# A change to a kernel

A Trainium2 kernel in Tile for eight cores. Each change is traced through the code before it is run; then its result is given, and at the end why.

## The inputs

From the reference program:

~~~python
D_MODEL = 2048
BATCH = 1
SEQ = 256
DEPTH = 2
N_META = 16
BLOCK = 128
WINDOW = 128
META_PAD = BLOCK - N_META
HEAD_DIM = 64
N_Q_HEADS = 16
N_KV_HEADS = 4
Q_PER_KV = N_Q_HEADS // N_KV_HEADS
ATTN_WIDTH = N_Q_HEADS * HEAD_DIM
KV_WIDTH = N_KV_HEADS * HEAD_DIM
SSM_WIDTH = D_MODEL // 2
SSM_GROUP = 16
SSM_GROUPS = SSM_WIDTH // SSM_GROUP
SSM_STATE = 64
DT_MIN = 1e-3
DT_MAX = 1e-1
D_FF = 4 * D_MODEL
N_BUCKETS = 32
MAX_DISTANCE = 128
DN_ALPHA = (2 * DEPTH) ** 0.25
DN_BETA = (8 * DEPTH) ** -0.25
LN_EPS = 1e-5
NEG_INF = -1e30
IN_WIDTH = ATTN_WIDTH + 2 * KV_WIDTH + SSM_WIDTH + 2 * D_MODEL
SPLITS = [ATTN_WIDTH, ATTN_WIDTH + KV_WIDTH, ATTN_WIDTH + 2 * KV_WIDTH,
          ATTN_WIDTH + 2 * KV_WIDTH + SSM_WIDTH]
kernel_name = 'hybrid_s5_swa_gated_deepnorm'
~~~

The reference program's inputs, by name, type and shape, before any split over the cores:

~~~text
x: bfloat16 [1, 256, 2048]
meta_tokens: bfloat16 [16, 2048]
ln_emb_g: bfloat16 [2048]
ln_emb_b: bfloat16 [2048]
rel_bias: bfloat16 [32, 16]
in_proj: bfloat16 [2, 2048, 6656]
gate_b: bfloat16 [2, 4096]
attn_sinks: bfloat16 [2, 16]
ssm_lambda_re: bfloat16 [2, 64, 64]
ssm_lambda_im: bfloat16 [2, 64, 64]
ssm_log_step: bfloat16 [2, 64]
ssm_b_re: bfloat16 [2, 64, 64, 16]
ssm_b_im: bfloat16 [2, 64, 64, 16]
ssm_c_re: bfloat16 [2, 64, 16, 64]
ssm_c_im: bfloat16 [2, 64, 16, 64]
ssm_d: bfloat16 [2, 64, 16]
ssm_w_glu: bfloat16 [2, 1024, 1024]
w_attn_up: bfloat16 [2, 1024, 2048]
w_ssm_up: bfloat16 [2, 1024, 2048]
w_out: bfloat16 [2, 2048, 2048]
ln_mix_g: bfloat16 [2, 2048]
ln_mix_b: bfloat16 [2, 2048]
w_mlp_up: bfloat16 [2, 2048, 8192]
w_mlp_down: bfloat16 [2, 8192, 2048]
ln_mlp_g: bfloat16 [2, 2048]
ln_mlp_b: bfloat16 [2, 2048]
~~~

## The kernel

This version passes the check below. Parts that the changes do not touch are left out, as marked.

~~~python
import math
import numpy as np
import concourse.bass as bass
from concourse import mybir
BF = mybir.dt.bfloat16
F32 = mybir.dt.float32
ALU = mybir.AluOpType
ACT = mybir.ActivationFunctionType
AX = mybir.AxisListType
ALL8 = ("core_a", "core_b", "hbm")
GROUPS = [list(range(8))]
ALPHA = 4.0 ** 0.25
LN_EPS = 1e-5
NEG = -1e30
MAGIC = 12582912.0
TWO_PI = 2.0 * math.pi
WTAB = 383 + 287
def input_shard_spec():
    return {
        "rel_bias": (None, ALL8),
        "attn_sinks": (None, ALL8),
        "ssm_lambda_re": (None, ALL8, None),
# ... lines 23 to 36 left out
NT = 145
def _sel():
    t = np.zeros((6, 2, 128), np.float32)
    t[4:6, 0, :] = 1.0
    t[0:2, 1, :] = 1.0
    return t
def _pairsum():
    t = np.zeros((16, 2), np.float32)
    t[0::2, 0] = 1.0
    t[1::2, 1] = 1.0
    return t
def _bucket(n):
    n = np.maximum(n, 0)
    nf = np.maximum(n, 1).astype(np.float32)
    large = 16 + (np.log(nf / np.float32(16)) / np.float32(math.log(8.0)) * np.float32(16)).astype(np.int32)
    large = np.minimum(large, 31)
    return np.where(n < 16, n, large)
def _one_hot():
    t = np.zeros((33, WTAB), np.float32)
    for j in range(383):
        d = 255 - j
        t[_bucket(np.array(d)) if 0 <= d < 128 else 32, j] = 1.0
    for j in range(287):
        d = 271 - j
        t[_bucket(np.array(d)) if d >= 0 else 32, 383 + j] = 1.0
    return t
class Half:
    def __init__(self, tag, base, n):
        self.tag, self.base, self.n = tag, base, n
        self.meta = tag == "A"
def kernel(tc, ins, outs):
    nc = tc.nc
    V, S, P, T = nc.vector, nc.scalar, nc.gpsimd, nc.tensor
    out = outs[0]
    HA, HB = Half("A", 0, 144), Half("B", 144, 128)
    HALVES = (HA, HB)
    from contextlib import ExitStack
    with ExitStack() as es:
# ... lines 75 to 80 left out
        def sb(shape, dt, name, tag=None, bufs=1):
            return ap_.tile(shape, dt, name=name, tag=tag or name, bufs=bufs)
        def bank(name="mm", bufs=4):
            return pp.tile([128, 512], F32, name=name, tag=name, bufs=bufs)
        def bank16(name="tr", bufs=2):
            return pp.tile([128, 1024], BF, name=name, tag=name, bufs=bufs)
# ... lines 87 to 96 left out
        ident = cp.tile([128, 128], BF, name="ident")
        vecs = cp.tile([128, 128], BF, name="vecs")
        prow = cp.tile([32, 128], BF, name="prow")
        lsr = cp.tile([8, 2], BF, name="lsr")
        drow = cp.tile([2, 128], BF, name="drow")
        def vload(eng, nm, r0, sl):
            src = ins[nm][sl]
            if len(src.shape) == 2:
                v = src.rearrange("l (k p) -> (l k) p", p=128)
            else:
                v = src.rearrange("(k p) -> k p", p=128)
            eng.dma_start(vecs[r0:r0 + v.shape[0], :], v)
        V.memset(prow[:], 0.0)
        nc.sync.dma_start(xa[:], ins["x"][0, 0:128, :])
        S.dma_start(xm[:], ins["meta_tokens"][:, :])
        P.dma_start(ident[:], id_dram[:])
        S.dma_start(prow[0:8, :], ins["ssm_lambda_re"][:, :, :].rearrange("l (j g) n -> (l j) (g n)", g=2))
        S.dma_start(prow[8:16, :], ins["ssm_lambda_im"][:, :, :].rearrange("l (j g) n -> (l j) (g n)", g=2))
        S.dma_start(lsr[:], ins["ssm_log_step"][:, :].rearrange("l (j g) -> (l j) g", g=2))
        vload(nc.sync, "ln_emb_g", 0, slice(None))
        vload(nc.sync, "ln_emb_b", 16, slice(None))
        bnat = cp.tile([128, 2, 2, 4, 16], BF, name="bnat")
        cnat = cp.tile([128, 2, 2, 2, 64], BF, name="cnat")
        for l in range(2):
            for c, bn in enumerate(("ssm_b_re", "ssm_b_im")):
                P.dma_start(bnat[:, c, l, :, :], ins[bn][l, :, :, :].rearrange("(j g) n p -> (g n) j p", g=2))
            if l == 0:
                for c, cn in enumerate(("ssm_c_re", "ssm_c_im")):
                    P.dma_start(cnat[:, :, c, 0, :], ins[cn][:, :, :, :].rearrange("l g p n -> (g p) l n"))
                P.dma_start(drow[:], ins["ssm_d"][:, :, :].rearrange("l g p -> l (g p)"))
        relb = cp.tile([33, 2], BF, name="relb")
        ohf = cp.tile([33, WTAB], BF, name="ohf")
        sinkt = cp.tile([128, 2, 2], BF, name="sinkt")
        sel = cp.tile([6, 2, 128], BF, name="sel")
        prs = cp.tile([16, 2], F32, name="prs")
        V.memset(relb[32:33, :], NEG)
        def late_loads():
            P.dma_start(relb[0:32, :], ins["rel_bias"][:, :])
            P.dma_start(ohf[:], oh_dram[:])
            P.dma_start(sinkt[:], ins["attn_sinks"][:, :].rearrange("l h -> (l h)").partition_broadcast(128))
            P.dma_start(sel[:], sel_dram[:])
            P.dma_start(prs[:], prs_dram[:])
        wz = cp.tile([128, 128], BF, name="wz")
        V.memset(wz[:], 0.0)
        dup = cp.tile([64, 128], BF, name="dup")
        eo = cp.tile([128, 3], BF, name="eo")
        mhalf = cp.tile([128, 4], F32, name="mhalf")
        V.memset(mhalf[:], -0.5)
        iot = cp.tile([128, NT], F32, name="iot")
        P.iota(iot[:], pattern=[[1, NT]], base=0, channel_multiplier=0, allow_small_or_imprecise_dtypes=True)
        V.memset(eo[:], 0.0)
        V.memset(eo[:, 1:2], 1.0 / 2048)
        gb_last = []
        W = {}
        NW = 22
        inflight = []
        DEPTH = 3
        def paced(out_, in_):
            d = nc.sync.dma_start(out_, in_)
            if len(inflight) >= DEPTH:
                tc.add_manual_dep(d.ins, inflight[-DEPTH].ins.name,
                                  mybir.DependencyInfo(mybir.DependencyClass.Sync, mybir.DependencyReason.DATA), reason="pace")
            inflight.append(d)
        def wload(l, t, src):
            for i in range(2):
                m = t.shape[1] // 2
                paced(t[:, i * m:(i + 1) * m, :], src[:, i * m:(i + 1) * m, :])
        def wtile(name):
            return wp.tile([128, 2048], BF, name=name, tag="w", bufs=NW)
        def load_in(l):
            ip = ins["in_proj"]
            for nm in ("u", "q", "kv"):
                t = wtile(f"w{nm}{l}")[:].rearrange("p (k c) -> p k c", c=128)
                for c in range(2):
                    rows, ks = slice(c * 1024, c * 1024 + 1024), slice(c * 8, c * 8 + 8)
                    if nm != "kv":
                        o = (1536 if nm == "u" else 0) + pid * 128
# ... lines 174 to 178 left out
                W[nm, l] = t
                if l == 0 and nm == "q":
                    nc.sync.dma_start(xb[:], ins["x"][0, 128:256, :])
            for s in range(2):
# ... lines 183 to 186 left out
        def load_mid(l):
            t = wtile(f"wglu{l}")[:, 0:1024].rearrange("p (k c) -> p k c", c=128)
            wload(l, t, ins["ssm_w_glu"][l, :, :].rearrange("(k p) c -> p k c", p=128))
            W["glu", l] = t
            for nm, src in (("au", "w_attn_up"), ("su", "w_ssm_up")):
                t = wtile(f"w{nm}{l}")[:].rearrange("p (k c) -> p k c", c=256)
                wload(l, t, ins[src][l, :, :].rearrange("(k p) c -> p k c", p=128))
                W[nm, l] = t
            for c in range(2):
                t = wtile(f"wo{c}{l}")[:].rearrange("p (k c) -> p k c", c=256)
                wload(l, t, ins["w_out"][l, c * 1024:c * 1024 + 1024, :].rearrange("(k p) c -> p k c", p=128))
                W["out", l, c] = t
        def load_up(l):
            for c in range(8):
                t = wtile(f"wup{c}{l}")[:].rearrange("p (k c) -> p k c", c=1024)
                wload(l, t, ins["w_mlp_up"][l, c * 256:c * 256 + 256, :].rearrange("(k p) c -> p k c", p=128))
                W["up", l, c] = t
        def load_dn(l):
            for c in range(8):
                t = wtile(f"wdn{c}{l}")[:].rearrange("p (k c) -> p k c", c=256)
                wload(l, t, ins["w_mlp_down"][l, :, c * 256:c * 256 + 256].rearrange("(k p) c -> p k c", p=128))
                W["dn", l, c] = t
        load_in(0)
        gbs = ins["gate_b"][:, :].rearrange("l (s c) -> (l s) c", s=2)
        for a in range(2):
            nc.sync.dma_start(prow[16 + 4 * a:20 + 4 * a, :], gbs[:, bass.ds(pid * 256 + 128 * a, 128)])
        vload(nc.sync, "ln_mix_g", 32, slice(None))
        vload(nc.sync, "ln_mix_b", 64, slice(None))
        vload(nc.sync, "ln_mlp_g", 96, (0, slice(None)))
        vload(nc.sync, "ln_mlp_b", 112, (0, slice(None)))
        load_mid(0)
        load_up(0)
        lsb = cp.tile([8, 2, 64], BF, name="lsb")
        par = cp.tile([128, 40], F32, name="par")
        vecE = cp.tile([128, 2, 16], F32, name="vecE")
        def early_params():
            V.tensor_copy(lsb[:], lsr[:].unsqueeze(2).to_broadcast([8, 2, 64]))
            pps = bank16()
            T.transpose(pps[:, 0:16], prow[0:16, :], ident[0:16, 0:16])
            T.transpose(pps[:, 32:40], lsb[:].rearrange("p a b -> p (a b)"), ident[0:8, 0:8])
            T.transpose(pps[:, 64:96], vecs[0:32, :], ident[0:32, 0:32])
            V.tensor_copy(par[:, 0:16], pps[:, 0:16])
            V.tensor_copy(par[:, 32:40], pps[:, 32:40])
            V.tensor_copy(vecE[:].rearrange("p a b -> p (a b)"), pps[:, 64:96])
            V.tensor_copy(dup[:, 0:64], ident[0:64, 0:64])
            V.tensor_copy(dup[:, 64:128], ident[0:64, 0:64])
        vecT = cp.tile([128, 8, 16], F32, name="vecT")
        own = cp.tile([128, 8, 2], F32, name="own")
        aown = cp.tile([128, 8, 2], F32, name="aown")
        gbh = cp.tile([128, 8], F32, name="gbh")
        def late_params():
            vp = bank16()
            T.transpose(vp[:, 0:128], vecs[:], ident[:])
            T.transpose(vp[:, 128:160], prow[:], ident[0:32, 0:32])
            V.tensor_copy(vecT[:].rearrange("p a b -> p (a b)"), vp[:, 0:128])
            V.tensor_copy(par[:, 16:24], vp[:, 144:152])
            V.tensor_copy(own[:], vecT[:, :, bass.ds(pid_v * 2, 2)])
            V.tensor_scalar(aown[:], own[:], ALPHA, None, op0=ALU.mult)
            V.tensor_scalar(gbh[:], par[:, 16:24], 0.5, None, op0=ALU.mult)
        LNV = {("mix", 0): (2, 4), ("mix", 1): (3, 5), ("mlp", 0): (6, 7)}
        hT, R, ah, gah, vown = {}, {}, {}, {}, {}
        def rstd_of(var, rows):
            ve = sb([128, 1], F32, "bnve", bufs=2)
            V.tensor_scalar(ve[0:rows, :], var, LN_EPS, None, op0=ALU.add)
            rs = sb([128, 1], F32, "bnrs", bufs=3)
            P.tensor_tensor(rs[0:rows, :], ve[0:rows, :], mhalf[0:rows, 0:1], ALU.pow)
            return rs
        def tok_stats(xt):
            st_ = sb([128, 4, 6], F32, "bnst", bufs=2)
            for c in range(4):
                V.bn_stats(st_[:, c, :], xt[:, c * 512:(c + 1) * 512])
            mv = sb([128, 2], F32, "bnmv", bufs=2)
            V.bn_aggr(mv[:], st_[:])
            return mv, rstd_of(mv[:, 1:2], 128)
        def tok_norm(xt, xn, mv, rs):
            for c in range(2):
                sl = slice(c * 1024, c * 1024 + 1024)
                V.tensor_scalar(xn[:, sl], xt[:, sl], mv[:, 0:1], rs[:], op0=ALU.subtract, op1=ALU.mult)
        def meta_sum(s, i, xt, xn):
            S.activation(xn[:], xt[:], ACT.Square if i else ACT.Copy, accum_out=s[:, i:i + 1])
        def warm(k):
            ps = bank("sc", 2)
            for i in range(k):
                T.matmul(ps[:, 0:128], wz[:], wz[:], start=True, stop=True)
        def meta_stats(s):
            m = sb([16, 4], F32, "mm4")
            V.tensor_scalar(m[:, 0:2], s[:], 1.0 / 2048, None, op0=ALU.mult)
            V.tensor_tensor(m[:, 2:3], m[:, 0:1], m[:, 0:1], ALU.mult)
            V.tensor_tensor(m[:, 1:2], m[:, 1:2], m[:, 2:3], ALU.subtract)
            rs = rstd_of(m[:, 1:2], 16)
            return m, rs
        def meta_norm(m, rs, xt, xn):
            V.scalar_tensor_tensor(m[:, 3:4], m[:, 0:1], -1.0, rs[0:16, :], op0=ALU.mult, op1=ALU.mult)
            S.activation(xn[:, 0:1024], xt[:, 0:1024], ACT.Identity, bias=m[:, 3:4], scale=rs[0:16, :])
            V.tensor_scalar(xn[:, 1024:2048], xt[:, 1024:2048], rs[0:16, :], m[:, 3:4], op0=ALU.mult, op1=ALU.add)
        def embed_T(h, xn, xmn=None):
            ht = sb([128, 16, h.n], BF, f"hT{h.tag}", tag=f"hR{h.tag}")
            o = 16 if h.meta else 0
            pss = []
            for k in range(16):
                if k % 4 == 0:
                    pss.append(bank16("mm", 4))
                b = (k % 4) * h.n + o
                T.transpose(pss[-1][:, b:b + 128], xn[:, k * 128:(k + 1) * 128], ident[:])
            for k in range(16):
                b = (k % 4) * h.n
                if h.meta:
                    T.transpose(pss[k // 4][:, b:b + 16], xmn[:, k * 128:(k + 1) * 128], ident[0:16, 0:16])
            for k in range(16):
                b = (k % 4) * h.n
# ... lines 297 to 299 left out
                else:
                    S.activation(ht[:, k, :], src, ACT.Identity, bias=vecE[:, 1, k:k + 1], scale=vecE[:, 0, k:k + 1])
            hT[h.tag] = ht
        def own_embed(h):
            t = sb([128, 2, h.n], F32, f"ah{h.tag}")
            V.tensor_scalar(t[:], hT[h.tag][:, bass.ds(pid_v * 2, 2), :], ALPHA, None, op0=ALU.mult)
            ah[h.tag] = t
            g_own(h, ("mix", 0))
        def g_own(h, key):
            gi = LNV[key][0]
            t = sb([128, 2, h.n], F32, f"gah{h.tag}")
            for a in range(2):
                V.tensor_scalar(t[:, a, :], ah[h.tag][:, a, :], own[:, gi, a:a + 1], None, op0=ALU.mult)
            gah[h.tag] = t
        lr, li, ls = par[:, 0:8], par[:, 8:16], par[:, 32:40]
        def t8(name):
            return cp.tile([128, 8], F32, name=name)
        def ts(o, a, s1, s2, op0, op1=None):
            if op1 is None:
                V.tensor_scalar(o, a, s1, None, op0=op0)
            else:
                V.tensor_scalar(o, a, s1, s2, op0=op0, op1=op1)
        def rnd(o, a):
            ts(o, a, MAGIC, MAGIC, ALU.add, ALU.subtract)
        dt8, th, kk, phi, dec, ang, ar, ai = (t8(n) for n in ("dt8", "th", "kk", "phi", "dec", "ang", "ar", "ai"))
        tmp1, tmp2, den, zr, zi, nr = (t8(n) for n in ("tmp1", "tmp2", "den", "zr", "zi", "nr"))
        SC = 6.283185
        C1 = 6.28125
        ang2 = cp.tile([128, 2, 8], F32, name="ang2")
        sc2 = cp.tile([128, 2, 8], F32, name="sc2")
        def chain1():
            V.tensor_tensor(den[:], lr, lr, ALU.mult)
            V.tensor_tensor(tmp2[:], li, li, ALU.mult)
            V.tensor_tensor(den[:], den[:], tmp2[:], ALU.add)
            V.reciprocal(den[:], den[:])
            V.tensor_tensor(tmp1[:], lr, dt8[:], ALU.mult)
            S.activation(dec[:], tmp1[:], ACT.Exp)
            V.tensor_tensor(th[:], li, dt8[:], ALU.mult)
            ts(kk[:], th[:], 1.0 / TWO_PI, None, ALU.mult)
# ... lines 339 to 346 left out
        def chain2():
            V.tensor_tensor(ai[:], sc2[:, 0, :], dec[:], ALU.mult)
            V.tensor_tensor(ar[:], sc2[:, 1, :], dec[:], ALU.mult)
            ts(nr[:], ar[:], 1.0, None, ALU.subtract)
            V.tensor_tensor(zr[:], nr[:], lr, ALU.mult)
            V.tensor_tensor(tmp1[:], ai[:], li, ALU.mult)
            V.tensor_tensor(zr[:], zr[:], tmp1[:], ALU.add)
            V.tensor_tensor(zr[:], zr[:], den[:], ALU.mult)
            V.tensor_tensor(zi[:], ai[:], lr, ALU.mult)
            V.tensor_tensor(tmp2[:], nr[:], li, ALU.mult)
            V.tensor_tensor(zi[:], zi[:], tmp2[:], ALU.subtract)
            V.tensor_tensor(zi[:], zi[:], den[:], ALU.mult)
        hpi = cp.tile([128, 2], F32, name="hpi")
        V.memset(hpi[:, 0:1], SC * 0.25)
        V.memset(hpi[:, 1:2], 0.0)
        TAB = {}
        def table_arg(l, nm, eng):
# ... lines 364 to 368 left out
            eng.tensor_scalar(r[:], base[:], sh, MAGIC, op0=ALU.add, op1=ALU.add)
            if eng is V:
                V.scalar_tensor_tensor(r[:], r[:], -MAGIC, base[:], op0=ALU.add, op1=ALU.subtract)
            else:
# ... lines 373 to 375 left out
        def table_sin(l, nm, r):
            i = 0 if nm == "c" else 1
            t = cp.tile([128, 4, NT], BF, name=f"tab{nm}{l}")
            S.activation(t[:], r[:], ACT.Sin, bias=hpi[:, i:i + 1], scale=-SC)
            TAB[nm, l] = t
        SB_, SC_, SD_ = {}, {}, {}
        BDT, CDT = {}, {}
        for l in range(2):
            BDT[l] = cp.tile([128, 2, 4, 128], BF, name=f"bt{l}")
            CDT[l] = cp.tile([128, 3, 4, 2, 16], BF, name=f"cd{l}")
        def ssm_zero():
            for l in range(2):
                P.memset(BDT[l][:], 0.0)
                V.memset(CDT[l][:], 0.0)
        def ssm_b(l):
            zrl = zr[:, 4 * l:4 * l + 4].unsqueeze(2).to_broadcast([128, 4, 16])
            zil = zi[:, 4 * l:4 * l + 4].unsqueeze(2).to_broadcast([128, 4, 16])
            m = [sb([128, 4, 16], F32, f"bm{i}") for i in range(4)]
            V.tensor_tensor(m[0][:], bnat[:, 0, l], zrl, ALU.mult)
            V.tensor_tensor(m[1][:], bnat[:, 1, l], zil, ALU.mult)
            V.tensor_tensor(m[2][:], bnat[:, 1, l], zrl, ALU.mult)
            V.tensor_tensor(m[3][:], bnat[:, 0, l], zil, ALU.mult)
            bd = sb([128, 2, 4, 2, 16], BF, "bd")
            V.memset(bd[:], 0.0)
            for c, (x, y, op) in enumerate(((0, 1, ALU.subtract), (2, 3, ALU.add))):
                for g in range(2):
                    r = slice(64 * g, 64 * g + 64)
                    V.tensor_tensor(bd[r, c, :, g, :], m[x][r], m[y][r], op)
            bt = BDT[l]
            ps = bank16()
            for c in range(2):
                T.transpose(ps[:, c * 128:(c + 1) * 128], bd[:, c].rearrange("p a b d -> p (a b d)"), ident[:])
            for j in range(4):
                r = slice(32 * j, 32 * j + 32)
                V.tensor_copy(bt[r, :, j, :], ps[r, 0:256].rearrange("p (c x) -> p c x", c=2))
            SB_[l] = bt
        def ssm_c(l):
            cd = CDT[l]
            S.copy(cnat[:, l, :, 1, :], cnat[:, l, :, 0, :])
            ps = bank16()
            for c in range(2):
                T.transpose(ps[:, c * 128:(c + 1) * 128], cnat[:, l, c].rearrange("p a b -> p (a b)"), ident[:])
            for o, c, sg in ((0, 0, 1.0), (1, 0, -1.0), (2, 1, -1.0)):
                sv = ps[:, c * 128:(c + 1) * 128].rearrange("p (j g w) -> p j g w", g=2, w=16)
                for g in range(2):
                    r = slice(64 * g, 64 * g + 64)
                    S.mul(cd[r, o, :, g, :], sv[r, :, g, :], sg)
            SC_[l] = cd
        def ssm_d():
            ps = bank16()
            T.transpose(ps[:, 0:2], drow[:], ident[0:2, 0:2])
            V.tensor_copy(par[:, 24:26], ps[:, 0:2])
            for l in range(2):
                dd = cp.tile([128, 128], BF, name=f"dd{l}")
                S.mul(dd[:], ident[:], par[:, 24 + l:25 + l])
                SD_[l] = dd
        scr = nc.dram_tensor("bias_scr", [2, 128, WTAB], BF, kind="Internal")
        b2 = cp.tile([128, 2, 272], BF, name="b2")
        b1 = cp.tile([128, 2, 144], BF, name="b1")
        b0 = cp.tile([16, 2, 16], BF, name="b0")
        BT = (b2, b1, b0)
        def bias_tables():
            for h in range(2):
                tb = sb([128, WTAB], BF, f"tb{h}", tag="big", bufs=5)
                for c0, c1 in ((0, 383), (383, WTAB)):
                    ps = bank("sc", 2)
                    T.matmul(ps[:, 0:c1 - c0], relb[:, h:h + 1].to_broadcast([33, 128]), ohf[:, c0:c1], start=True, stop=True)
                    S.copy(tb[:, c0:c1], ps[:, 0:c1 - c0])
                P.dma_start(scr[h, :, :], tb[:])
            def skew(dst, off, rows, w):
                P.dma_start(dst, bass.AP(scr, off, [[WTAB - 1, rows], [128 * WTAB, 2], [1, w]]))
            skew(b2[:, :, 16:272], 127, 128, 256)
            skew(b2[:, :, 0:16], 383 + 127, 128, 16)
            skew(b1[:, :, 0:16], 383 + 255, 128, 16)
            skew(b0[:, :, 0:16], 383 + 271, 16, 16)
            V.tensor_copy(b1[:, :, 16:144], b2[:, :, 144:272])
        def gather(dst, src, pattern, stream):
            with tc.collective(replica_groups=GROUPS, shared_outs=[dst], sems=1, stream=stream) as cc:
                (recv,) = cc.sems
                inc = cc.remote_dma_broadcast_einops(dst, src, remote_sem=recv, repeat=pattern)
                cc.wait_inc(recv, inc, acquire=[dst])
        def scatter(dst, src, pattern, stream):
            with tc.collective(replica_groups=GROUPS, shared_outs=[dst], sems=1, stream=stream) as cc:
                (recv,) = cc.sems
                inc = cc.remote_dma_broadcast_einops(dst, src, remote_sem=recv, rearrange=pattern)
                cc.wait_inc(recv, inc, acquire=[dst])
        st = {}
        gprev = {}
        KV = {}
        WG, RW, RB = {}, {}, {}
        def group(l, h, fold, tl, c0=0):
            g = h.tag
            src = R[g] if fold else hT[g]
            nn = st["n", g]
            n = nn - c0
            lead = fold is not None and h.meta
            w = n + 2 if lead else n
            ps = bank()
            for i, (idx, wf) in enumerate(tl):
                for k in range(16):
                    mov = src[:, k // 2, k % 2, c0:c0 + w] if fold else src[:, k, c0:c0 + n]
                    T.matmul(ps[:, i * w:(i + 1) * w], wf(k), mov, start=(i == 0 and k == 0), stop=(k == 15 and i == len(tl) - 1 and (lead or not fold)))
            m = len(tl)
            zv = ps[:, 0:m * w].rearrange("p (i c) -> p i c", c=w)[:, :, 0:n]
            if not fold:
                return zv
            fb, fw = (bank("sc", 2), n) if lead else (ps, w)
            if lead:
                gs = sb([128, 3, 2, 2], BF, "gsrc", bufs=3)
                gv = ps[:, 0:m * w].rearrange("p (i c) -> p i c", c=w)[:, :, n:n + 2]
                V.tensor_copy(gs[:, 0:m], gv.unsqueeze(3).to_broadcast([128, m, 2, 2]))
                tp = bank16()
                for i in range(m):
                    T.transpose(tp[0:4, i * 128:(i + 1) * 128], gs[:, i].rearrange("p a b -> p (a b)"), ident[:])
                wg = sb([4, 3, 128], BF, f"wg{fold[0]}{tl[0][0]}")
                S.copy(wg[:, 0:m].rearrange("p a b -> p (a b)"), tp[0:4, 0:m * 128])
                for i, (idx, wf) in enumerate(tl):
                    WG[fold, idx] = wg[:, i, :]
            for i, (idx, wf) in enumerate(tl):
                T.matmul(fb[:, i * fw:i * fw + n], WG[fold, idx], RW[g][0:4, c0:c0 + n], start=lead, stop=(lead or i == m - 1))
            if not lead:
                return zv
            fs = sb([128, 3, n], F32, "fold")
            S.copy(fs[:, 0:m].rearrange("p a b -> p (a b)"), fb[:, 0:m * n])
            z = sb([128, 3, n], BF if fold[0] == "up" else F32, "zf")
            V.tensor_tensor(z[:, 0:m], zv, fs[:, 0:m], ALU.add)
            return z[:, 0:m]
        def infold(l):
            return ("in", l) if l else None
        def q_u(l, h):
            g, n = h.tag, h.n
            z = group(l, h, infold(l), [(0, lambda k: W["u", l][:, k, :])])
            u = sb([128, n], BF, f"u{g}")
            if l:
                V.tensor_tensor(u[:], z[:, 0, :], RB[g][:, 0, 0:n], ALU.mult)
            else:
                S.copy(u[:], z[:, 0, :])
            st["u", g] = u
        def qkv(l, h):
# ... lines 515 to 521 left out
            else:
                S.mul(q[:], z[:, 0, :], 0.125)
                S.copy(kv[:], z[:, 1, :])
            if h.meta:
                KV["k"] = sb([128, 272], BF, "kT")
                KV["v"] = sb([128, 3, 64], BF, "vtok")
            kp = bank("sc", 2)
            T.matmul(kp[:, 0:n], dup[:], kv[0:64, :], start=True, stop=True)
            S.copy(KV["k"][:, h.base:h.base + n], kp[:, 0:n])
            o = 16 if h.meta else 0
            vp = bank("sc", 2)
            T.matmul(vp[:, 0:64], kv[64:128, o:o + 128], ident[64:128, 64:128], start=True, stop=True)
            S.copy(KV["v"][:, 1 if h.meta else 2, :], vp[:, 0:64])
            if h.meta:
                T.matmul(vp[0:16, 64:128], kv[64:128, 0:16], ident[64:128, 64:128], start=True, stop=True)
                S.copy(KV["v"][0:16, 0, :], vp[0:16, 64:128])
            st["q", g] = q
        def ssm(l, h):
            ssm_x(l, h)
            ssm_y(l, h)
        def ssm_x(l, h):
            g, n = h.tag, h.n
            u = st["u", g]
            X = sb([128, 8, n], BF, "X", tag="big", bufs=5)
            for b0 in range(0, 8, 3):
                m = min(3, 8 - b0)
                ps = bank()
                for i in range(m):
                    c, j = divmod(b0 + i, 4)
                    T.matmul(ps[:, i * n:(i + 1) * n], SB_[l][:, c, j, :], u[:], start=True, stop=True)
                S.copy(X[:, b0:b0 + m, :].rearrange("p a b -> p (a b)"), ps[:, 0:m * n])
            Xv = X[:].rearrange("p (c j) t -> p c j t", c=2)
            cosb = TAB["c", l][:, :, 0:n].unsqueeze(1).to_broadcast([128, 2, 4, n])
            sinb = TAB["s", l][:, :, 0:n].unsqueeze(1).to_broadcast([128, 2, 4, n])
            P1 = sb([128, 2, 4, n], BF, "P1", tag="big", bufs=5)
            P2 = sb([128, 2, 4, n], BF, "P2", tag="big", bufs=5)
            V.tensor_tensor(P1[:], Xv, cosb, ALU.mult)
            V.tensor_tensor(P2[:], Xv, sinb, ALU.mult)
            V.tensor_tensor(P1[:, 0], P1[:, 0], P2[:, 1], ALU.add)
            V.tensor_tensor(P1[:, 1], P1[:, 1], P2[:, 0], ALU.subtract)
            G = sb([128, 2, 4, n], BF, "G", tag="big", bufs=5)
            for j in range(4):
                for c in range(2):
                    init = 0.0 if h.meta else gprev["G"][:, c, j:j + 1]
                    V.tensor_tensor_scan(G[:, c, j, :], dec[:, 4 * l + j:4 * l + j + 1].to_broadcast([128, n]), P1[:, c, j, :], init, op0=ALU.mult, op1=ALU.add)
            if h.meta:
                gc = sb([128, 2, 4], F32, "gcar")
                c1 = sb([128, 2, 4], F32, "gc1")
                c2 = sb([128, 2, 4], F32, "gc2")
                last = G[:, :, :, n - 1]
                V.tensor_tensor(c1[:], last, TAB["c", l][:, :, n].unsqueeze(1).to_broadcast([128, 2, 4]), ALU.mult)
                V.tensor_tensor(c2[:], last, TAB["s", l][:, :, n].unsqueeze(1).to_broadcast([128, 2, 4]), ALU.mult)
                V.tensor_tensor(gc[:, 0], c1[:, 0], c2[:, 1], ALU.subtract)
                V.tensor_tensor(gc[:, 1], c1[:, 1], c2[:, 0], ALU.add)
                gprev["G"] = gc
            st["G", g, "s"] = G, cosb, sinb
        def ssm_y(l, h):
            g, n = h.tag, h.n
            u = st["u", g]
            G, cosb, sinb = st["G", g, "s"]
            Q1 = sb([128, 2, 4, n], BF, "P1", tag="big", bufs=5)
            Q2 = sb([128, 2, 4, n], BF, "P2", tag="big", bufs=5)
            V.tensor_tensor(Q1[:], G[:], cosb, ALU.mult)
            V.tensor_tensor(Q2[:], G[:], sinb, ALU.mult)
            ps = bank()
            y = ps[:, 0:n]
            T.matmul(y, SD_[l][:], u[:], start=True, stop=False)
            cd = SC_[l]
            for j in range(4):
                yj = ps[32 * j:32 * j + 32, 0:n]
                for i, (o, rhs) in enumerate(((0, Q1[:, 0, j, :]), (1, Q2[:, 1, j, :]), (2, Q2[:, 0, j, :]), (2, Q1[:, 1, j, :]))):
                    T.matmul(yj, cd[:, o, j].rearrange("p a b -> p (a b)"), rhs, start=False, stop=(i == 3), tile_position=(0, 32 * j))
            c0 = 16 if (l == 1 and h.meta) else 0
            n = n - c0
            y = ps[:, c0:c0 + n]
            a = sb([128, n], F32, "ge1", bufs=2)
            b = sb([128, n], F32, "ge2", bufs=2)
            S.activation(a[:], y, ACT.Square)
            ts(a[:], a[:], 0.044715, 1.0, ALU.mult, ALU.add)
            V.tensor_tensor(b[:], a[:], y, ALU.mult)
            S.activation(b[:], b[:], ACT.Tanh, scale=math.sqrt(2.0 / math.pi))
            Y = sb([128, n], BF, f"Y{g}")
            V.scalar_tensor_tensor(Y[:], b[:], 1.0, y, op0=ALU.add, op1=ALU.mult)
            yg = sb([128, 8, n], BF, f"yg{g}", tag=f"f{g}")
            gather(yg[:], Y[:], "R p f -> S p R f", "y" + g)
            st["Y", g], st["yg", g] = Y, yg
        def attn(l, h):
            g = h.tag
            q = st["q", g]
            n = h.n
            skip = l == 1 and h.meta
            c0 = 16 if skip else 0
            n = n - c0
            pay = sb([128, 2, n], BF, f"pay2{g}")
            blocks = []
            if h.meta:
                if not skip:
                    blocks.append((0, 16, 16, 2, [(0, 16, 0)]))
                blocks.append((16, 128, 144, 1, [(0, 16, 0), (16, 128, 1)]))
            else:
                blocks.append((0, 128, 272, 0, [(0, 16, 0), (16, 128, 1), (144, 128, 2)]))
            for (q0, nq, nk, bi, segs) in blocks:
                op = bank("sc", 2)
                for hd in range(2):
                    hp = slice(hd * 64, hd * 64 + 64)
                    sp = bank("sc", 2)
                    T.matmul(sp[0:nq, nk:nk + 1], ident[0:nq, 0:nq], sinkt[0:nq, l, hd:hd + 1], start=True, stop=True)
                    T.matmul(sp[0:nq, 0:nk], ident[0:nq, 0:nq], BT[bi][0:nq, hd, 0:nk], start=True, stop=False)
                    T.matmul(sp[0:nq, 0:nk], q[hp, q0:q0 + nq], KV["k"][hp, 0:nk], start=False, stop=True)
                    mx = sb([128, 1], F32, "mx", bufs=4)
                    V.tensor_reduce(mx[0:nq, :], sp[0:nq, 0:nk + 1], axis=AX.X, op=ALU.max, negate=True)
                    pr = sb([128, 273], BF, "pr", bufs=3)
                    sm = sb([128, 1], F32, "sm", bufs=4)
                    S.activation(pr[0:nq, 0:nk + 1], sp[0:nq, 0:nk + 1], ACT.Exp, bias=mx[0:nq, :], accum_out=sm[0:nq, :])
                    V.reciprocal(sm[0:nq, :], sm[0:nq, :])
                    V.tensor_scalar(pr[0:nq, 0:nk], pr[0:nq, 0:nk], sm[0:nq, :], None, op0=ALU.mult)
                    pt = bank16()
                    for i, (k0, w, vi) in enumerate(segs):
                        T.transpose(pt[0:w, i * 128:i * 128 + nq], pr[0:nq, k0:k0 + w], ident[0:nq, 0:nq])
                    pts = sb([128, 3, 128], BF, "pts", bufs=2)
                    V.tensor_copy(pts[0:16, 0, 0:nq], pt[0:16, 0:nq])
                    if len(segs) > 1:
                        ng = len(segs) - 1
                        V.tensor_copy(pts[:, 1:1 + ng, 0:nq], pt[:, 128:128 + ng * 128].rearrange("p (a b) -> p a b", b=128))
                    for i, (k0, w, vi) in enumerate(segs):
                        T.matmul(op[hp, 0:nq], KV["v"][0:w, vi, :], pts[0:w, i, 0:nq], start=(i == 0), stop=(i == len(segs) - 1))
                V.tensor_copy(pay[:, 0, q0 - c0:q0 - c0 + nq], op[:, 0:nq])
            st["pay2", g] = pay
        def gates(l, h, which=(0, 1)):
            g = h.tag
            c0 = 16 if (l == 1 and h.meta) else 0
            n = h.n - c0
            for s in which:
                tg = sb([128, 2, n], BF, f"tg{s}{g}")
                z = group(l, h, infold(l), [(3 + 2 * s + a, lambda k, a=a: W["g", l, s, k // 8][:, k % 8, a * 128:(a + 1) * 128]) for a in range(2)], c0)
                if l:
                    zz = sb([128, 2, n], F32, "gz", tag="t32", bufs=3)
                    V.tensor_tensor(zz[:], z, RB[g][:, 0, c0:c0 + n].unsqueeze(1).to_broadcast([128, 2, n]), ALU.mult)
                    z = zz
                for a in range(2):
                    i = 4 * a + 2 * l + s
                    S.activation(tg[:, a, :], z[:, a, :], ACT.Tanh, bias=gbh[:, i:i + 1], scale=0.5)
                if s == 1:
                    ts(tg[:], tg[:], 0.25, 0.25, ALU.mult, ALU.add)
                st["tg", s, g] = tg
        def glu(l, h):
            g = h.tag
            yg, Y, pay = st["yg", g], st["Y", g], st["pay2", g]
            n = Y.shape[1]
            ps = bank()
            for k in range(8):
                T.matmul(ps[:, 0:n], W["glu", l][:, k, :], yg[:, k, :], start=(k == 0), stop=(k == 7))
            t = sb([128, n], BF, "glt", bufs=2)
            S.activation(t[:], ps[:, 0:n], ACT.Tanh, scale=0.25)
            V.scalar_tensor_tensor(pay[:, 1, :], t[:], 1.0, Y[:], op0=ALU.add, op1=ALU.mult)
            ag = sb([128, 8, 2, n], BF, f"ag{g}", tag=f"rx{g}")
            gather(ag[:], pay[:], "R p a f -> S p R a f", "a" + g)
            st["ag", g] = ag
        def ups(l, h):
            g = h.tag
            ag = st["ag", g]
            n = ag.shape[3]
            pa, pS = bank(), bank()
            for ps, nm, z in ((pa, "au", 0), (pS, "su", 1)):
                for a in range(2):
                    for k in range(8):
                        T.matmul(ps[:, a * n:(a + 1) * n], W[nm, l][:, k, a * 128:(a + 1) * 128], ag[:, k, z, :], start=(k == 0), stop=(k == 7))
            ta, tS = st["tg", 0, g], st["tg", 1, g]
            m1 = sb([128, 2 * n], F32, "m1", tag="t32", bufs=3)
            m2 = sb([128, 2 * n], F32, "m2", tag="t32", bufs=3)
            V.scalar_tensor_tensor(m1[:], ta[:].rearrange("p a b -> p (a b)"), 1.0, pa[:, 0:2 * n], op0=ALU.add, op1=ALU.mult)
            V.tensor_tensor(m2[:], tS[:].rearrange("p a b -> p (a b)"), pS[:, 0:2 * n], ALU.mult)
            pay = sb([128, 2, n], BF, f"pay3{g}")
            V.tensor_tensor(pay[:].rearrange("p a b -> p (a b)"), m1[:], m2[:], ALU.add)
            mg = sb([128, 8, 2, n], BF, f"mg{g}", tag=f"rx2{g}")
            gather(mg[:], pay[:], "R p a f -> S p R a f", "m" + g)
            st["mg", g] = mg
        def new_pay(h, n, key):
            gi, bi = LNV[key]
            w = n + 2 if h.meta else n
            pay = sb([128, 2, w], BF, f"payv{h.tag}")
            if h.meta:
                for i, r in enumerate((gi, bi)):
                    V.tensor_copy(pay[:, :, n + i:n + i + 1], own[:, r, :].unsqueeze(2))
            return pay
        def send_v(h, n, pay):
            w = pay.shape[2]
            r = sb([128, 8, 2, w], BF, f"R{h.tag}", tag=f"hR{h.tag}")
            gather(r[:], pay[:], "R p a f -> S p R a f", "v" + h.tag)
            R[h.tag] = r
        def send_stats(h, n, v):
            g = h.tag
            sq = sb([128, 2, n], BF, f"sq{g}")
            S.activation(sq[:], v[:], ACT.Square)
            sp = bank("sc", 2)
            for i, src in enumerate((v, sq)):
                for t in range(2):
                    T.matmul(sp[0:2, 0:n], eo[:, 1 - i:3 - i], src[:, t, :], start=(i == 0 and t == 0), stop=(i == 1 and t == 1))
            spay = sb([2, n], F32, f"spay{g}")
            V.tensor_copy(spay[:], sp[0:2, 0:n])
            G = sb([16, n], F32, f"G{g}")
            gather(G[:], spay[:], "R p f -> S (R p) f", g + "s")
            st["G", g] = G
        def rsqrt(y, x):
            I32 = mybir.dt.int32
            w = x.shape[1]
            sh = sb([128, 2], I32, "nsh", bufs=2)[:, 0:w]
            t = sb([128, 2], F32, "nt", bufs=2)[:, 0:w]
            ts(sh, x.bitcast(I32), 1, None, ALU.logical_shift_right)
            ts(y.bitcast(I32), sh, -1.0, 1597463007.0, ALU.mult, ALU.add)
            for _ in range(3):
                V.tensor_tensor(t, y, y, ALU.mult)
                V.scalar_tensor_tensor(t, t, -0.5, x, op0=ALU.mult, op1=ALU.mult)
                V.scalar_tensor_tensor(y, t, 1.5, y, op0=ALU.add, op1=ALU.mult)
        def columns(G, offs):
            ps = bank("sc", 2)
            w = len(offs)
            for i, o in enumerate(offs):
                T.matmul(ps[:, 2 * i:2 * i + 2], G[:, o:o + 128], prs[:], start=True, stop=True)
            pv = ps[:, 0:2 * w].rearrange("p (w s) -> p w s", s=2)
            x3 = sb([128, 3, 2], F32, "x3", bufs=3)
            va = sb([128, 2], F32, "va", bufs=3)[:, 0:w]
            nm = x3[:, 0, 0:w]
            ts(nm, pv[:, :, 0], -1.0, None, ALU.mult)
            V.tensor_tensor(va, nm, nm, ALU.mult)
            V.scalar_tensor_tensor(va, va, -1.0, pv[:, :, 1], op0=ALU.mult, op1=ALU.add)
            ts(va, va, 0.0, LN_EPS, ALU.max, ALU.add)
            rsqrt(x3[:, 2, 0:w], va)
            V.tensor_tensor(x3[:, 1, 0:w], va, x3[:, 2, 0:w], ALU.mult)
            return x3
        def rows_of(h, n):
            g = h.tag
            meta = n == 144
            w = 2 if meta else 1
            x3 = columns(st["G", g], (16, 0) if meta else (0,))
            sv = sb([128, 2, 3, 2], BF, "sv", bufs=3)
            xv = x3[:, :, 0:w].rearrange("p a w -> p w a")
            V.tensor_copy(sv[:, 0:w, :, 0], xv)
            V.tensor_tensor(sv[:, 0:w, :, 1], xv, sv[:, 0:w, :, 0], ALU.subtract)
            rp = bank("sc", 2)
            T.matmul(rp[0:6, n - 128:n], sv[:, 0].rearrange("p a b -> p (a b)"), ident[:], start=True, stop=True)
            if meta:
                T.matmul(rp[0:6, 0:16], sv[:, 1].rearrange("p a b -> p (a b)"), ident[:, 0:16], start=True, stop=True)
            rw = sb([6, n], BF, f"rw{g}")
            V.tensor_copy(rw[:], rp[0:6, 0:n])
            RW[g] = rw
            bp = bank("sc", 2)
            bpv = bp[:, 0:2 * n].rearrange("p (a b) -> p a b", a=2)
            for i in range(2):
                T.matmul(bpv[:, i, :], sel[:, i, :], rw[:], start=True, stop=True)
            rb = sb([128, 2, n], F32, f"rb{g}")
            S.copy(rb[:], bpv)
            RB[g] = rb
            st["n", g] = n
        def residual(h, n, key, nxt):
            g = h.tag
            gi, bi = LNV[key]
            rb, v = RB[g], vown[g]
            t = sb([128, 2, n], F32, "rt", tag="t32", bufs=3)
# ... lines 781 to 783 left out
            for a in range(2):
                ts(a_[:, a, :], t[:, a, :], aown[:, gi, a:a + 1], aown[:, bi, a:a + 1], ALU.mult, ALU.add)
            ah[g] = a_
            if nxt:
                g_own_n(h, n, nxt)
        def g_own_n(h, n, key):
            gi = LNV[key][0]
            t = sb([128, 2, n], F32, f"gah{h.tag}")
            for a in range(2):
                ts(t[:, a, :], ah[h.tag][:, a, 0:n], own[:, gi, a:a + 1], None, ALU.mult)
            gah[h.tag] = t
        def outp(l, h):
# ... lines 796 to 798 left out
            gi = LNV["mix", l][0]
            c0 = ah[g].shape[2] - n
            pay = new_pay(h, n, ("mix", l))
            ps = bank()
            for a in range(2):
                for k in range(16):
                    T.matmul(ps[:, a * n:(a + 1) * n], W["out", l, k // 8][:, k % 8, a * 128:(a + 1) * 128], mg[:, k // 2, k % 2, :], start=(k == 0), stop=(k == 15))
            for a in range(2):
                V.scalar_tensor_tensor(pay[:, a, 0:n], ps[:, a * n:(a + 1) * n], hown[:, gi, a:a + 1], gah[g][:, a, c0:c0 + n], op0=ALU.mult, op1=ALU.add)
            send_v(h, n, pay)
            v = sb([128, 2, n], BF, f"v{g}")
            V.scalar_tensor_tensor(v[:], ps[:, 0:2 * n].rearrange("p (a b) -> p a b", a=2), 0.5, ah[g][:, :, c0:c0 + n], op0=ALU.mult, op1=ALU.add)
            vown[g] = v
            send_stats(h, n, v)
        def mid_norm(l, h):
            n = st["mg", h.tag].shape[3]
            rows_of(h, n)
        def mid_res(l, h):
            g = h.tag
            n = st["n", g]
            residual(h, n, ("mix", l), ("mlp", 0) if l == 0 else None)
            r2 = sb([128, n], F32, f"r2{g}")
            V.tensor_tensor(r2[:], RB[g][:, 0, :], RB[g][:, 0, :], ALU.mult)
            st["r2", g] = r2
        def mlp_up(l, h, parts=(0, 1, 2)):
# ... lines 824 to 828 left out
            for b0 in (3 * p for p in parts):
                m = min(3, 8 - b0)
                z = group(l, h, ("up", l), [(b0 + i, lambda k, c=b0 + i: W["up", l, k // 2][:, k % 2, c * 128:c * 128 + 128]) for i in range(m)])
                fr = sb([128, 3, n], BF, "fr", bufs=2)
                if h.meta:
                    V.scalar_tensor_tensor(f[:, b0:b0 + m, :], z, 0.0, z, op0=ALU.max, op1=ALU.mult)
                else:
                    S.activation(fr[:, 0:m, :], z, ACT.Relu)
                    V.tensor_tensor(f[:, b0:b0 + m, :], fr[:, 0:m, :], fr[:, 0:m, :], ALU.mult)
        def mlp_down(l, h, parts=(0, 1, 2, 3, 4, 5)):
# ... lines 839 to 844 left out
            for p in parts:
                b0 = 3 * p
                m = min(3, 16 - b0)
                ps = bank()
                for i in range(m):
                    c = b0 + i
# ... lines 851 to 855 left out
                else:
                    S.copy(dst, ps[:, 0:m * n])
            if 5 in parts:
                rr = sb([128, 8, 2, n], BF, f"rr{g}", tag=f"rx{g}")
                scatter(rr[:], fs[:].rearrange("p (s a) f -> p s a f", s=8), "R p S a f -> S p R a f", "r" + g)
                st["rr", g] = rr
        def mlp_red(l, h):
            g = h.tag
            rr = st["rr", g]
            n = rr.shape[3]
            ps = bank()
            for r in range(8):
                T.matmul(ps[:, 0:2 * n], ident[:], rr[:, r].rearrange("p a b -> p (a b)"), start=(r == 0), stop=(r == 7))
            t = sb([128, 2, n], F32, "mt", tag="t32", bufs=3)
            V.tensor_tensor(t[:], ps[:, 0:2 * n].rearrange("p (a b) -> p a b", a=2), st["r2", g][:].unsqueeze(1).to_broadcast([128, 2, n]), ALU.mult)
# ... lines 871 to 879 left out
            if l == 1:
                tp = bank16()
                for a in range(2):
                    T.transpose(tp[:, a * 128:(a + 1) * 128], v[:, a, :], ident[:])
                pay = sb([128, 256], BF, f"payv{g}")
                V.tensor_copy(pay[:], tp[:, 0:256])
# ... lines 886 to 889 left out
        def final(h):
# ... lines 891 to 894 left out
            o1 = sb([128, 2048], BF, f"o1{g}", tag=f"rx2{g}")
            r0 = 0 if h.meta else 128
            for c in range(4):
                sl = slice(c * 512, (c + 1) * 512)
                S.activation(o1[:, sl].rearrange("p (r c) -> p r c", r=2), R[g][:, 2 * c:2 * c + 2, :], ACT.Identity, bias=nm[:], scale=x3[:, 2, 0:1])
                V.tensor_tensor(o1[:, sl], o1[:, sl], gb_last[0][:, sl], ALU.mult)
                V.tensor_tensor(o1[:, sl], o1[:, sl], gb_last[1][:, sl], ALU.add)
                nc.sync.dma_start(out[0, r0:r0 + 128, sl], o1[:, sl])
        ENG = mybir.EngineType
        with tc.manual_schedule(engines={ENG.DVE, ENG.Activation, ENG.Pool, ENG.PE}):
# ... lines 905 to 910 left out
            early_params()
            S.activation(dt8[:], ls, ACT.Exp)
            warm(40)
            tok_norm(xa, xnA, mvA, rsA)
# ... lines 915 to 937 left out
            hown = cp.tile([128, 8, 2], F32, name="hown")
# ... lines 939 to 941 left out
        def front(l):
            attn(l, HA)
            if l == 0:
                mvB, rsB = tok_stats(xb)
                tok_norm(xb, xnB, mvB, rsB)
                embed_T(HB, xnB)
            gates(l, HA, (0,))
            q_u(l, HB)
            glu(l, HA)
            ssm_x(l, HB)
            qkv(l, HB)
            gates(l, HA, (1,))
            if l == 0:
                own_embed(HA)
            ups(l, HA)
            ssm_y(l, HB)
            gates(l, HB)
            attn(l, HB)
            if l == 0:
                own_embed(HB)
                load_in(1)
                load_mid(1)
                load_up(1)
                load_dn(1)
            else:
                for i, nm in enumerate(("ln_mlp_g", "ln_mlp_b")):
                    t = wtile(f"gbl{i}")
                    nc.sync.dma_start(t[:], ins[nm][1, :].partition_broadcast(128))
                    gb_last.append(t)
            outp(l, HA)
            glu(l, HB)
# ... lines 973 to 1012 left out
~~~

## The check

Each version is built for the chip and then run in the instruction-level simulator with its race detector on. The run must end, and the outputs must be finite and agree with the reference within bounds. A version can fail by a data race, a semaphore race, a deadlock, NaN or inf, wrong values, a read of memory that it has not written, or a refusal by the build. The simulator fills memory that was never written with NaN and refuses most reads of bytes that still belong to an earlier tile. Tile gives a tile its slot at its first write; tiles of one tag take their slots in the order in which the code first writes them, while other ready work may be reordered; a deadlock over slots is found when the kernel is built.

## Change 1, to the kernel above

~~~diff
--- before.py
+++ after.py
@@ -448,7 +448,6 @@
             skew(b2[:, :, 0:16], 383 + 127, 128, 16)
             skew(b1[:, :, 0:16], 383 + 255, 128, 16)
             skew(b0[:, :, 0:16], 383 + 271, 16, 16)
-            V.tensor_copy(b1[:, :, 16:144], b2[:, :, 144:272])
         def gather(dst, src, pattern, stream):
             with tc.collective(replica_groups=GROUPS, shared_outs=[dst], sems=1, stream=stream) as cc:
                 (recv,) = cc.sems
@@ -608,43 +607,62 @@
         def attn(l, h):
             g = h.tag
             q = st["q", g]
-            n = h.n
             skip = l == 1 and h.meta
             c0 = 16 if skip else 0
-            n = n - c0
+            n = h.n - c0
             pay = sb([128, 2, n], BF, f"pay2{g}")
-            blocks = []
+            if l == 0 and h.meta:
+                V.tensor_copy(b1[:, :, 16:144], b2[:, :, 144:272])
+            runs = []
             if h.meta:
+                sp = bank("sc", 2)
+                runs.append((16, 128, 144, 1, sp[:, 0:290].rearrange("p (h c) -> p h c", h=2), None, [(0, 16, 0), (16, 128, 1)]))
                 if not skip:
-                    blocks.append((0, 16, 16, 2, [(0, 16, 0)]))
-                blocks.append((16, 128, 144, 1, [(0, 16, 0), (16, 128, 1)]))
+                    runs.append((0, 16, 16, 2, sp[0:16, 290:324].rearrange("p (h c) -> p h c", h=2), None, [(0, 16, 0)]))
             else:
-                blocks.append((0, 128, 272, 0, [(0, 16, 0), (16, 128, 1), (144, 128, 2)]))
-            for (q0, nq, nk, bi, segs) in blocks:
+                runs.append((0, 128, 272, 0, None, [bank("sc", 2)[:, 0:273] for _ in range(2)], [(0, 16, 0), (16, 128, 1), (144, 128, 2)]))
+            for q0, nq, nk, bi, sv, sl, segs in runs:
+                for hd in range(2):
+                    hp = slice(hd * 64, hd * 64 + 64)
+                    s_ = sl[hd] if sl else sv[:, hd, :]
+                    T.matmul(s_[:, nk:nk + 1], ident[0:nq, 0:nq], sinkt[0:nq, l, hd:hd + 1], start=True, stop=True)
+                    T.matmul(s_[:, 0:nk], ident[0:nq, 0:nq], BT[bi][0:nq, hd, 0:nk], start=True, stop=False)
+                    T.matmul(s_[:, 0:nk], q[hp, q0:q0 + nq], KV["k"][hp, 0:nk], start=False, stop=True)
+            work = []
+            for q0, nq, nk, bi, sv, sl, segs in runs:
+                mx = sb([128, 2], F32, "mx", bufs=4)
+                sm = sb([128, 2], F32, "sm", bufs=4)
+                pr = sb([128, 2, 273], BF, "pr", bufs=2)
+                if sv is not None:
+                    V.tensor_reduce(mx[0:nq, :], sv, axis=AX.X, op=ALU.max, negate=True)
+                for hd in range(2):
+                    s_ = sl[hd] if sl else sv[:, hd, :]
+                    if sv is None:
+                        V.tensor_reduce(mx[0:nq, hd:hd + 1], s_, axis=AX.X, op=ALU.max, negate=True)
+                    S.activation(pr[0:nq, hd, 0:nk + 1], s_, ACT.Exp, bias=mx[0:nq, hd:hd + 1], accum_out=sm[0:nq, hd:hd + 1])
+                work.append((pr, sm))
+            for (q0, nq, nk, bi, sv, sl, segs), (pr, sm) in zip(runs, work):
+                V.reciprocal(sm[0:nq, :], sm[0:nq, :])
+                for hd in range(2):
+                    V.tensor_scalar(pr[0:nq, hd, 0:nk], pr[0:nq, hd, 0:nk], sm[0:nq, hd:hd + 1], None, op0=ALU.mult)
+            pts_ = []
+            for (q0, nq, nk, bi, sv, sl, segs), (pr, sm) in zip(runs, work):
+                m = len(segs)
+                pt = bank16()
+                pv = pt[:, 0:2 * m * 128].rearrange("p (h s c) -> p h s c", h=2, s=m)
+                for hd in range(2):
+                    for i, (k0, w, vi) in enumerate(segs):
+                        T.transpose(pv[0:w, hd, i, 0:nq], pr[0:nq, hd, k0:k0 + w], ident[0:nq, 0:nq])
+                pts = sb([128, 2, 3, 128], BF, "pts", bufs=2)
+                S.copy(pts[0:16, :, 0, 0:nq], pv[0:16, :, 0, 0:nq])
+                if m > 1:
+                    V.tensor_copy(pts[:, :, 1:m, 0:nq], pv[:, :, 1:m, 0:nq])
+                pts_.append(pts)
+            for (q0, nq, nk, bi, sv, sl, segs), pts in zip(runs, pts_):
                 op = bank("sc", 2)
                 for hd in range(2):
-                    hp = slice(hd * 64, hd * 64 + 64)
-                    sp = bank("sc", 2)
-                    T.matmul(sp[0:nq, nk:nk + 1], ident[0:nq, 0:nq], sinkt[0:nq, l, hd:hd + 1], start=True, stop=True)
-                    T.matmul(sp[0:nq, 0:nk], ident[0:nq, 0:nq], BT[bi][0:nq, hd, 0:nk], start=True, stop=False)
-                    T.matmul(sp[0:nq, 0:nk], q[hp, q0:q0 + nq], KV["k"][hp, 0:nk], start=False, stop=True)
-                    mx = sb([128, 1], F32, "mx", bufs=4)
-                    V.tensor_reduce(mx[0:nq, :], sp[0:nq, 0:nk + 1], axis=AX.X, op=ALU.max, negate=True)
-                    pr = sb([128, 273], BF, "pr", bufs=3)
-                    sm = sb([128, 1], F32, "sm", bufs=4)
-                    S.activation(pr[0:nq, 0:nk + 1], sp[0:nq, 0:nk + 1], ACT.Exp, bias=mx[0:nq, :], accum_out=sm[0:nq, :])
-                    V.reciprocal(sm[0:nq, :], sm[0:nq, :])
-                    V.tensor_scalar(pr[0:nq, 0:nk], pr[0:nq, 0:nk], sm[0:nq, :], None, op0=ALU.mult)
-                    pt = bank16()
                     for i, (k0, w, vi) in enumerate(segs):
-                        T.transpose(pt[0:w, i * 128:i * 128 + nq], pr[0:nq, k0:k0 + w], ident[0:nq, 0:nq])
-                    pts = sb([128, 3, 128], BF, "pts", bufs=2)
-                    V.tensor_copy(pts[0:16, 0, 0:nq], pt[0:16, 0:nq])
-                    if len(segs) > 1:
-                        ng = len(segs) - 1
-                        V.tensor_copy(pts[:, 1:1 + ng, 0:nq], pt[:, 128:128 + ng * 128].rearrange("p (a b) -> p a b", b=128))
-                    for i, (k0, w, vi) in enumerate(segs):
-                        T.matmul(op[hp, 0:nq], KV["v"][0:w, vi, :], pts[0:w, i, 0:nq], start=(i == 0), stop=(i == len(segs) - 1))
+                        T.matmul(op[hd * 64:hd * 64 + 64, 0:nq], KV["v"][0:w, vi, :], pts[0:w, hd, i, 0:nq], start=(i == 0), stop=(i == len(segs) - 1))
                 V.tensor_copy(pay[:, 0, q0 - c0:q0 - c0 + nq], op[:, 0:nq])
             st["pay2", g] = pay
         def gates(l, h, which=(0, 1)):
~~~

### Trace

1. Inventory by hunk, in the diff's order.
 - `bias_tables`: loses `V.tensor_copy(b1[:, :, 16:144], b2[:, :, 144:272])`.
 - `attn` head: `n = h.n - c0`; the b1 copy reappears under `l == 0 and h.meta`.
 - `runs`: for the meta half, one "sc" bank `sp` holds both blocks, columns 0:290 and, on partitions 0:16, 290:324. For the other half, two "sc" banks, one per head.
 - Scores: three matmuls per head and run, now ahead of any softmax work.
 - Softmax: mx and sm become [128, 2], pr becomes [128, 2, 273] with 2 slots, and one reduce covers both heads on the meta half.
 - Transposes: one "tr" bank per run for both heads; pts is [128, 2, 3, 128]; the 16-row part moves to `S.copy`.
 - Output: one "sc" bank `op` per run, then the copy into `pay`.

2. The moved copy. Who writes b1 columns 16:144 before the first read? The only reader is `BT[bi][0:nq, hd, 0:nk]` with bi=1, on the meta half. In `front`, `attn(l, HA)` at l=0 issues the copy before its own score matmuls. At l=1 b1, a one-slot constant, still holds the data. The copy reads b2 columns 144:272, inside the skew DMA's 16:272, so Tile orders it after that DMA. The call of `bias_tables` is in left-out lines, but b1 columns 0:16, b2 and b0 come from the same function. The read is covered.

3. Column arithmetic of `sp`. Run (16,128,144): 290 = 2 × 145, so head 0 is 0:145 and head 1 is 145:290. Each head writes 0:144 with bias and q·k, and column 144 with the sink. Run (0,16,16): 34 = 2 × 17, so 290:307 and 307:324, each with 16 score columns and one sink. All 324 columns fit in the 512 of a bank. `V.tensor_reduce(mx[0:nq, :], sv, ...)` reads [128, 2, 145] or [16, 2, 17] and yields two columns, every element written. On the other half, 273 = 272 + 1 per bank.

4. Do start flags in a shared bank destroy a partial sum? The Trainium skill's PSUM page says a first matmul clears the written bits of the whole bank over the quadrants it writes, not the data. Order for head 0: sink start; bias start, clearing bits and setting those of 0:144; q·k without start, adding there. Head 1's sink start follows only after head 0's sum is complete. The last trip is run 2, head 1: sink at 323, bias at 307:323, q·k at 307:323. No start falls between any bias and its q·k. Cleared bits on finished data matter only to a later non-start matmul, and none revisits those columns. The sums survive.

5. Can row tiles collide in `sp`? Head 0's q·k uses rows 0:64 and head 1's rows 64:128, now in one bank. In run 1 the two are separated by head 1's sink and bias, which use all 128 rows. The new direct neighbour is run 1's head-1 q·k (rows 64:128, 128 output partitions) followed by run 2's head-0 sink (rows 0:16, 16 output partitions), both touching quadrant 0. The skill measures the collision for different row tiles "of one tiling mode"; these two have different tile sizes. It does not say what two modes side by side do, but it says MATMULs start and complete in program order. Within run 2, each q·k follows a bias matmul with a different row extent, again of differing size (16 rows against 64). A residual doubt remains here, with no printed line establishing a failure.

6. Engine against engine in one bank. On the meta half, the reduce on VectorE, two Exps on ScalarE, then run 2's reduce all touch `sp`. Likewise `S.copy(pts[0:16, :, 0, 0:nq], ...)` and `V.tensor_copy(pts[:, :, 1:m, 0:nq], ...)` both read one `pt` bank, and even two reads would collide. Tile serializes any same-bank pair of two engines within one tensor, so each waits for the other in program order. That costs time and gives no conflict.

7. Slots. "sc" has 2. Meta at l=0: sp, op, op; the second op takes the slot of sp, whose last readers, the Exps, were issued earlier. Other half: both score banks are held together, then op takes the first one after its Exp, also earlier in the order. "tr" has 2: at most two pt, the first emptied by its own copies. "pr" has 2: two runs, both released by transposes; the next `attn` comes later. "pts" has 2, and mx and sm have 4, against two runs at most. No wait points forward in program order, so no cycle forms.

8. Softmax content. Exp writes `pr[0:nq, hd, 0:nk + 1]` with `accum_out` into its own sm column; the reciprocal reads both columns after both are written. Each head then scales its own 0:nk. The odd head stride of 273 bf16 starts head 1 at byte 546, a multiple of 2, which is legal.

9. Transposes and gather. For m=2, pv spans 512 columns; for m=3, 768 of 1024. `pv[0:w, hd, i, 0:nq]` gets [w, nq] from [nq, w]; nq is 16 or 128, even, and starts are multiples of 128, so 2-byte pairs fill aligned words. The copy of 1:m reads only 128-row segments, all written. For m=1 only partitions 0:16 and columns 0:16 are read back. GpSimd touches none of this; ScalarE may read bf16 PSUM.

10. Output. `op` head 0 fills partitions 0:64 and head 1 64:128, disjoint quadrants, so starts do not interfere. The pay slots are 0:16 and 16:144 at l=0, 0:128 at l=1 meta (q0 - c0 = 0), and 0:128 on the other half; every column is written.

11. SBUF growth: pr 3 × 546 to 2 × 1092 bytes, pts 2 × 768 to 2 × 1536, mx and sm a few bytes; about 2.1 KB. The total cannot be formed, as several tiles are in left-out lines.

12. Weighing: every count agrees and each read has a writer. The riskiest new access is the packing of both heads and both blocks into one `sp` bank, closed for the sums by the order sink, bias, q·k within each head and for the engines by Tile's same-bank serialization. The row-tile adjacency and the unseen space total are the remaining doubts. The forecast is a pass.

Verdict before the run: it passes the check (chance of passing: 80 in 100).

### Result

The version failed with a data race.

~~~text
concourse.bass_interp.WorkerRaceCondition: Worker process crashed during simulation: 1 (exit code 1), 2 (exit code 1), 3 (exit code 1), 4 (exit code 1), 5 (exit code 1), 6 (exit code 1), 7 (exit code 1), 8 (exit code 1)
Worker 1 raised bass_rust.PsumBankConflict: PSUM bank conflict (core 0): PE WRITE(sc_688) and the earlier PE WRITE(sc_688) both use PSUM bank 3, partitions 0-31, and nothing orders them: the earlier instruction is PE instruction #330 and engine PE is only synchronized with PE instructions through #324. PSUM collision: two Tensor Engine matmuls from different row tiles (stationary operands at SBUF partitions 0 and 64, tiling mode 64x128) write the same PSUM bank quadrant (partitions 0-127 and 0-127) without ordering. The PE array runs different row tiles of one tiling mode concurrently; on trn2 [cut]
Prior Instruction I-691 :  PE Matmult out=[dt.float32@sc_688_set:[[512, 128], [1, 144]]] in=[dt.bfloat16@kT_581_set:[[272, 64], [1, 144]], dt.bfloat16@qA_577_set+16:[[144, 64], [1, 128]]] start_tensor_calc=False stop_tensor_calc=True tile_size=(64, 128) tile_position=(0, 0) ldweights=False  layer=timed_kernel
Current Instruction I-694 :  PE Matmult out=[dt.float32@sc_688_set+145:[[512, 128], [1, 144]]] in=[dt.bfloat16@kT_581_set+17408:[[272, 64], [1, 144]], dt.bfloat16@qA_577_set+9232:[[144, 64], [1, 128]]] start_tensor_calc=False stop_tensor_calc=True tile_size=(64, 128) tile_position=(64, 0) ldweights=False  layer=timed_kernel
Prior Instruction Traceback:
File "kernel.py", line 1006, in kernel
front(0)
File "kernel.py", line 961, in front
attn(l, HA)
File "kernel.py", line 630, in attn
T.matmul(s_[:, 0:nk], q[hp, q0:q0 + nq], KV["k"][hp, 0:nk], start=False, stop=True)
~~~

## Trying a fix

The message names two score matmuls into bank sc_688 in `attn(l, HA)`: I-691, head 0, stationary `q` at partition 0, columns 0:144, and I-694, head 1, partition 64, columns from 145. Both have tile size (64, 128). Change 1 put both heads in one `sp`; step 5 of the trace took head 1's sink and bias, which stand between them, for a separation. Those are 128-row matmuls on the same engine and supply no ordering for the pair that satisfies the checker. In the 16-query run the heads would again meet, and so would that run's head 0 with the first run's head 1. A repair can give each head its own bank. The blocks of one head may share it, since their q·k use the same rows. The other half already has one bank per head.

~~~diff
--- before.py
+++ after.py
@@ -616,8 +616,8 @@
             runs = []
             if h.meta:
-                sp = bank("sc", 2)
-                runs.append((16, 128, 144, 1, sp[:, 0:290].rearrange("p (h c) -> p h c", h=2), None, [(0, 16, 0), (16, 128, 1)]))
+                sp = [bank("sc", 2) for _ in range(2)]
+                runs.append((16, 128, 144, 1, None, [b[:, 0:145] for b in sp], [(0, 16, 0), (16, 128, 1)]))
                 if not skip:
-                    runs.append((0, 16, 16, 2, sp[0:16, 290:324].rearrange("p (h c) -> p h c", h=2), None, [(0, 16, 0)]))
+                    runs.append((0, 16, 16, 2, None, [b[0:16, 145:162] for b in sp], [(0, 16, 0)]))
             else:
                 runs.append((0, 128, 272, 0, None, [bank("sc", 2)[:, 0:273] for _ in range(2)], [(0, 16, 0), (16, 128, 1), (144, 128, 2)]))
~~~

Each bank now receives q·k from one row position only. Columns 0:145 and 145:162 are disjoint, and the second block starts after the first one's sum is done. The two score banks fill the two "sc" slots; each `op` waits for Exps issued before it, so no cycle forms. The reduce runs per head, through the branch the other half uses. The remaining risk is head 1's 64-row q·k beside the next run's 16-row sink, of another tile size. Chance of passing: 85 in 100.

The patched version passed the check.

The run confirms the per-head banks; the patched version was not run on a chip. The patch cures the fault. It gives up the one bank for both heads and the joint reduce on the meta half, leaving the `sv` branch unused. The try's "so would that run's head 0 with the first run's head 1" is too strong: those matmuls write 16 and 128 output partitions, so their tile sizes differ.

## Why change 1 failed

The rule stands in the message and in the Trainium skill's PSUM page: two TensorE writes from different row tiles of one tiling mode into one bank × quadrant collide, at disjoint columns too. Tile gives two TensorE instructions queue order only. Before the change `sp` was allocated inside the head loop, and a slot used again waits for the earlier tile's readers.

The skill measured this collision as error 1004 or wrong sums. Whether the two 128-row matmuls in between prevent it on a chip is not settled.

The trace in hindsight. The forecast was wrong. Step 5 named the deciding pair and dropped it: "In run 1 the two are separated by head 1's sink and bias, which use all 128 rows." For the next neighbours it rested on MATMULs that "start and complete in program order"; that order does not keep different row tiles from running at the same time. The PSUM page it used also says that different row tiles cannot share a bank at the same time and that software must synchronize them.

Step 5 then moved on to run 1 against run 2, where the tile sizes differ; the patched version still has such neighbours, in head 1's bank, and passed.

Step 12 called the packing closed for the engines by Tile's serialization, but that acts between different engines, not between two PE writes. It kept the row-tile adjacency only as a doubt. Run 2's heads at columns 290 and 307 likely met the same rule (not run). The column counts of step 3 and the order of starts in step 4 hold, but neither bears on row tiles.

To carry over. When a change packs several matmul outputs into one PSUM bank, list each one's contraction partitions: outputs from row tiles of one mode at different start partitions need separate banks, separate quadrants of the bank, or a real wait or an explicit drain, and other matmuls issued between them do not satisfy the checker.
